# Two-layer modulated backbone with GLU convolution, block attention and convolutional feed-forward

A Trainium2 kernel in raw Bass, and a series of changes to it. Each change is traced through the code, then its result is given.

The kernel walks a list of phases (`ph`) and gives each engine its own program for them, so every order between engines comes from explicit semaphores. The weight matrices arrive as units: `sp` loads `raw`, the ACT and DVE `split` it into `w_hi` and `w_lo`, and `unit` on the PE multiplies them with split activations such as `a_hi`/`a_lo` or `z_hi`/`z_lo` into two alternating PSUM slots in banks 0 to 3, which the ACT evacuates. By default, banks 4 and 5 hold the averages of the norms in `misc`, counted by `norm_step`. The conditioning vectors are made by `ada_rows` as two-partition rows in banks 6 and 7, copied by the ACT to `ada_row`, and turned by `ada_turn` into columns 320 to 511 of bank 5. There `modulation` on the DVE reads them, and `mod_ready` then releases `pre_tiles` on the ACT.

## The inputs

The reference program's inputs, by name, type and shape:

~~~text
x: float32 [1, 1024, 1024]
c: float32 [1, 1024]
ctx: float32 [1, 256, 1024]
c_ctx: float32 [1024]
ada_w: float32 [2, 1024, 6144]
ada_b: float32 [2, 6144]
norm_g: float32 [2, 4, 1024]
ffn_w_up: float32 [2, 1024, 5632]
ffn_conv_w: float32 [2, 3, 5632]
ffn_conv_b: float32 [2, 5632]
ffn_w_down: float32 [2, 2816, 1024]
cm_w_in: float32 [1, 1024, 2048]
cm_b_in: float32 [1, 2048]
cm_dw_w: float32 [1, 31, 1024]
cm_dw_b: float32 [1, 1024]
cm_ln_g: float32 [1, 1024]
cm_ln_b: float32 [1, 1024]
cm_w_out: float32 [1, 1024, 1024]
cm_b_out: float32 [1, 1024]
attn_w_qkv: float32 [1, 1024, 1536]
attn_sink: float32 [1, 16]
attn_w_o: float32 [1, 1024, 1024]
gm_w_in: float32 [0, 1024, 4096]
gm_b_in: float32 [0, 4096]
gm_ln_g: float32 [0, 2048]
gm_ln_b: float32 [0, 2048]
gm_w_s: float32 [0, 16, 128, 128]
gm_b_s: float32 [0, 16, 128]
gm_w_out: float32 [0, 2048, 1024]
~~~

## The kernel

This version passes the check below. Parts that the changes do not touch are left out, as marked.

~~~python
from contextlib import ExitStack
import numpy as np
import concourse.bass as bass
from concourse import mybir
ALU = mybir.AluOpType
ACT = mybir.ActivationFunctionType
F32 = mybir.dt.float32
F32R = mybir.dt.float32r
BF16 = mybir.dt.bfloat16
AX_X = mybir.AxisListType.X
ds = bass.ds
P = 128
D = 1024
KT = D // P
LAT, CTX = 1024, 256
TOK = LAT + CTX
FFN = 2816
FT = FFN // P
CW = 31
PAD = CW // 2
N_EVEN, N_ODD = CW // 2 + 2, CW // 2
HD = 64
NQ, NKV = 16, 4
QPK = NQ // NKV
BLK = 128
NB = LAT // BLK
NEG = -1e30
EPS = 1e-6
GROUPS = [(0, 8), (8, 7), (15, 7)]
N_MOD = 48
ADA_FIRST = 8
ADA_PER = (3, 2)
assert ADA_FIRST + KT * sum(ADA_PER) == N_MOD
ZC = PAD + LAT + PAD + CTX + PAD
CC = LAT + PAD + CTX
LAG = 5
VEC = {}
def _vec_layout():
    at = 0
    for name, n in (("ada_b0", 48), ("ada_b1", 48), ("norm_g", 64), ("cmb_in", 16), ("dw_w", 8 * CW), ("dw_b", 8),
                    ("ln_g", 8), ("ln_b", 8), ("b_out", 8), ("cond", 16), ("sink", 16),
                    ("cw0", 4 * 2 * FT), ("cw1", 4 * 2 * FT)):
        VEC[name] = (at, n)
        at += n
    return at
NV = _vec_layout()
def stream_units():
    at, out = 0, {}
    for name, n in (("glu", 16), ("cm_out", 8), ("ffn0", 68), ("qkv", 12), ("w_o", 8), ("ffn1", 68)):
        out[name] = at
        at += n
    return out, at
UNIT_AT, N_UNITS = stream_units()
def plan():
    A, B = dict(t0=0, n=640), dict(t0=640, n=640)
# ... lines 56 to 127 left out
def backbone(nc, xT, wstream, adastream, vec, consts, bconsts, rope, out):
    ph, n_pairs = plan()
    with ExitStack() as ctx:
        at = [(nc.sbuf_base + 31) // 32 * 32]
        def take(nbytes):
            a = at[0]
            at[0] += (nbytes + 31) // 32 * 32
            assert at[0] <= nc.sbuf_usable_end, at[0]
            return a
        def sb(name, shape, dt, offset):
            return nc.alloc_sbuf_tensor_at(name, shape, dt, offset=offset)
# ... lines 139 to 149 left out
        z_lo = sb("z_lo", [P, 8, 640], F32R, rZ + 8 * 640 * 4)
        ug = sb("ug", [P, 648], F32, rF)
        uv = sb("uv", [P, 648], F32, rF + 2592)
        cg = sb("cg", [P, 640], F32, rF + 2 * 2592)
        cv = sb("cv", [P, 640], F32, rF + 2 * 2592 + 2560)
        dw_acc = sb("dw_acc", [P, CC - 640 + PAD], F32, rF + 2 * 2592)
        ada_row = sb("ada_row", [2, 2, 2 * P], F32, rF + 2 * 2592 + 2688)
        assert (CC - 640 + PAD) * 4 <= 2688 and 2 * 2592 + 2688 + 2048 <= 4 * 2592
        raw = sb("raw", [P, 2, KT, P], F32, rW)
        w_hi = sb("w_hi", [P, 2, KT, P], F32R, rW + 2 * KT * P * 4)
        w_lo = sb("w_lo", [P, 2, KT, P], F32R, rW + 4 * KT * P * 4)
        qs_hi = sb("qs_hi", [P, NQ, BLK], F32R, rA)
        qs_lo = sb("qs_lo", [P, NQ, BLK], F32R, rA + 8192)
        prob = [sb(f"prob{j}", [P, QPK, 5 * BLK], F32, rA + 16384 + 10240 * j) for j in range(2)]
# ... lines 164 to 178 left out
        def wide_ap(name, w):
            if name[:2] == "c_":
                return c[:, :, CC - 640:CC] if name == "c_tail" else c[:, :, 0:w]
            return wide[name][:, :, 0:w]
# ... lines 183 to 193 left out
        PS = ctx.enter_context(nc.psum_tensor("PS", [P, 8, 512], F32))
        def sem(name):
            return ctx.enter_context(nc.semaphore(name))
        loaded = [sem(f"loaded{j}") for j in range(2)]
        hi_ready, lo_ready = sem("hi_ready"), sem("lo_ready")
        unit_done, evacuated = sem("unit_done"), sem("evacuated")
        ada_begun = [sem(f"ada_begun{j}") for j in range(4)]
        ada_loaded = [sem(f"ada_loaded{j}") for j in range(3)]
        ada_used, mod_ready, cond_ready = sem("ada_used"), sem("mod_ready"), sem("cond_ready")
        row_ready, ada_turned = sem("row_ready"), sem("ada_turned")
        const_loaded, rope_loaded = sem("const_loaded"), sem("rope_loaded")
        h_loaded = [sem(f"h_loaded{n}") for n in range(2)]
        eps_set, pad_set = sem("eps_set"), sem("pad_set")
        norm_step = sem("norm_step")
        in_normed, in_modulated, in_hi, in_lo = sem("in_normed"), sem("in_modulated"), sem("in_hi"), sem("in_lo")
        glu_done, dw_even, dw_odd = sem("glu_done"), sem("dw_even"), sem("dw_odd")
# ... lines 210 to 222 left out
        def above_zero(value):
            return not isinstance(value, int) or value > 0
        def repeat(eng, n, body):
            body(0)
            if n > 1:
                with eng.Fori(1, n) as i:
                    body(i)
        def repeat_or_unroll(eng, n, body, unroll):
            if unroll:
                for i in range(n):
                    body(i)
            else:
                repeat(eng, n, body)
        def first_of(i):
            return isinstance(i, int) and i == 0
        def col(name, n):
            return vec_sb[:, ds(VEC[name][0] + n, 1)]
        def two(ap2, w):
            return ap2.rearrange("p (a b) -> p a b", a=2)
        def slot(j, w):
            return PS[:, 2 * j:2 * j + 2, 0:w // 2]
        def ada_sums(tile, n):
            return PS[:, 5, ds(512 - 4 * N_MOD + 2 * tile, 2 * n)]
        def misc(w, bank=4):
            return PS[:, bank:bank + 2, 0:w // 2]
        def segments(t0, w):
            out = []
            if t0 < LAT:
                out.append((0, min(w, LAT - t0), 0))
            if t0 + w > LAT:
                out.append((max(0, LAT - t0), min(w, t0 + w - LAT), 1))
            return out
        def c_parts(t0, w):
            return [(t0 + o + (PAD if cond else 0), o, n) for o, n, cond in segments(t0, w)]
        def wide_rms(ap, w):
            return ap.unsqueeze(1).to_broadcast([P, KT, w])
        def attn_keys(n):
            window = [b for b in (n - 1, n, n + 1) if 0 <= b < NB]
            masks = {2 + i: (mask_left if b < n else mask_right) for i, b in enumerate(window) if b != n}
            return [LAT // BLK, LAT // BLK + 1] + window, masks
        block = ctx.enter_context(nc.Block())
        @block.sync
        def _(sp):
# ... lines 266 to 268 left out
            for j in range(4):
                n = ADA_FIRST // 4
                if j == 1:
                    sp.dma_start(h[:, :, 0:640], xT[:, :, 0:640]).then_inc(h_loaded[0], 16)
                sp.dma_start(ada_first[:, n * j:n * j + n], adastream[n * j:n * j + n].rearrange("g p k n -> p g k n")).then_inc(ada_begun[j], 16)
            for x in ph:
                if "pairs" not in x:
                    continue
                first = UNIT_AT[x["units"]]
                def load(i, x=x, first=first):
                    q = x["q"] + i
                    for j in range(2):
                        if above_zero(2 * q + j - 1):
                            sp.wait_ge(lo_ready, 2 * q + j - 1)
                        sp.dma_start(raw[:, j], wstream[first + 2 * i + j]).then_inc(loaded[j], 16)
# ... lines 284 to 289 left out
        def _(pool):
            nc.gpsimd.memset(eps_t[:], EPS).then_inc(eps_set, 1)
            pool.wait_ge(ada_used, ADA_FIRST)
            for o in (0, PAD + LAT, 2 * PAD + LAT + CTX):
                last = nc.gpsimd.memset(z[:, :, o:o + PAD], 0.0)
            last.then_inc(pad_set, 1)
            for x in ph:
                if x["kind"] == "glu":
                    if x["chunk"]["t0"] == 0:
                        pool.wait_ge(in_lo, 4 * x["n"])
                    else:
                        pool.wait_ge(dw_even, N_EVEN * KT)
                        pool.wait_ge(mod_ready, 4)
                    def load(i, x=x, n=x["ada_per"], slots=ada_slot[x["chunk"]["t0"] > 0]):
                        for r in range(n):
                            if not first_of(i):
                                pool.wait_ge(ada_used, x["ada"] + n * (i - 1) + r + 1)
                            pool.dma_start(slots[r], adastream[x["ada"] + n * i + r]).then_inc(ada_loaded[r], 16)
                    repeat(pool, 8, load)
                if x["kind"] != "attn":
                    continue
                for g in range(16):
                    G = 16 * x["a"] + g
# ... lines 313 to 319 left out
        def _(act):
            A = nc.scalar.activation
            def split(q, j):
                if isinstance(q, int) and q >= n_pairs:
                    return
                act.wait_ge(loaded[j], 16 * q + 16)
                if above_zero(2 * q + j - 1):
                    act.wait_ge(unit_done, 2 * q + j - 1)
                A(w_hi[:, j], raw[:, j], ACT.Copy).then_inc(hi_ready, 1)
            def ada_rows_out(g):
                act.wait_ge(ada_used, g + 1)
                if above_zero(g - 1):
                    act.wait_ge(ada_turned, g - 1)
                A(ada_row[:, g % 2], PS[0:2, 6 + g % 2, 0:2 * P], ACT.Copy).then_inc(row_ready, 1)
            def squares(x, src, t):
                if above_zero(x["s"]):
                    act.wait_ge(norm_step, x["s"])
                if above_zero(x["n"]):
                    act.wait_ge(in_lo, 4 * x["n"])
                A(t, src, ACT.Square).then_inc(norm_step, 1)
            def root(s, w, bank=4):
                act.wait_ge(norm_step, s)
                A(two(rms[:, 0:w], w), misc(w, bank), ACT.Sqrt, bias=eps_t[:]).then_inc(norm_step, 1)
            def chunk_of(x):
                return x["chunk"]["t0"], x.get("w", x["chunk"]["n"])
            def pre_squares(x):
                t0, w = chunk_of(x)
                t, hs = wide_ap(x["t"], w), h[:, :, t0:t0 + w]
                if x["layer"] == 0 and x["which"] == 0:
                    act.wait_ge(h_loaded[t0 > 0], 16)
                if x["t"] == "c_tail":
                    act.wait_ge(ada_used, ADA_FIRST + KT * ADA_PER[0])
                if x["t"] == "o32" and x["r"]:
                    act.wait_ge(rope_step, 3 * x["r"])
                if above_zero(x["k"]):
                    act.wait_ge(k_lo, x["k"])
                if above_zero(x["v"]):
                    act.wait_ge(v_stored, x["v"])
                squares(x, hs, t)
            def high_part(x, t, m):
                act.wait_ge(in_modulated, 4 * x["n"] + m + 1)
                A(a_hi[:, 2 * m:2 * m + 2, 0:t.shape[2]], t[:, 2 * m:2 * m + 2], ACT.Copy).then_inc(in_hi, 1)
            def pre_tiles(x, m):
                t0, w = chunk_of(x)
                t = wide_ap(x["t"], w)
                act.wait_ge(in_normed, 4 * x["n"] + m + 1)
                if m == 0:
                    act.wait_ge(mod_ready, 2 if x["layer"] == 0 and x["which"] == 0 else 6)
                    last_reader = x["q"] - 4 if "hosted" in x else x["q"]
                    if above_zero(2 * last_reader):
                        act.wait_ge(unit_done, 2 * last_reader)
                for k in (2 * m, 2 * m + 1):
                    for o, n, cnd in segments(t0, w):
                        md = mod[x["layer"]][:, cnd, 24 * x["which"]:24 * x["which"] + 24]
                        last = A(t[:, k, o:o + n], t[:, k, o:o + n], ACT.Identity, scale=md[:, 8 + k:9 + k], bias=md[:, k:k + 1])
                last.then_inc(in_modulated, 1)
                high_part(x, t, m)
            def post_squares(x):
                w = x["chunk"]["n"]
                if x["y"] == "y4":
                    act.wait_ge(y_added, x["d"])
                else:
                    act.wait_ge(evacuated, 2 * x["q"])
                squares(x, wide_ap(x["y"], w), wide_ap(x["t"], w))
            def ln_squares(x):
                act.wait_ge(norm_step, x["s"] + 6)
                for co, o, n in c_parts(*chunk_of(x)):
                    last = A(wide["t3"][:, :, o:o + n], c[:, :, co:co + n], ACT.Square)
                last.then_inc(norm_step, 1)
            def store(x):
                t0, w = chunk_of(x)
                act.wait_ge(norm_step, x["s"] + 9)
                act.dma_start(out[:, :, t0:t0 + w], h[:, :, t0:t0 + w]).then_inc(stored, 16)
            act.wait_ge(const_loaded, 48)
            act.wait_ge(eps_set, 1)
            cond = vec_sb[:, VEC["cond"][0]:VEC["cond"][0] + 16].rearrange("p (k a) -> p k a", a=2)
            A(silu_c[:], cond, ACT.Silu).then_inc(cond_ready, 1)
            for x in ph:
                if "hosted" in x:
                    continue
                kind, q0, s, ch = x["kind"], x["q"], x["s"], x.get("chunk")
                if kind in ("pre", "post", "ln"):
                    t0, w = ch["t0"], x.get("w", ch["n"])
                if kind == "pre":
                    if "mod" in x:
                        ada_rows_out(0)
                    pre_squares(x)
                    if "mod" in x:
                        for g in range(1, ADA_FIRST // 2):
                            ada_rows_out(g)
                    root(s + 5, w)
                    if "mod" in x:
                        for g in range(ADA_FIRST // 2, ADA_FIRST):
                            ada_rows_out(g)
                            if g == ADA_FIRST - 2:
                                split(0, 0)
                                split(0, 1)
                        act.dma_start(h[:, :, 640:TOK], xT[:, :, 640:TOK]).then_inc(h_loaded[1], 16)
                    for m in range(4):
                        pre_tiles(x, m)
                if kind == "post":
                    post_squares(x)
                    root(s + 5, w)
# ... lines 423 to 441 left out
                if kind == "glu":
                    def body(i, x=x):
                        q, g = x["q"] + i, x["g"] + i
                        if above_zero(g):
                            act.wait_ge(glu_done, g)
                        act.wait_ge(unit_done, 2 * q + 1)
                        A(two(ug[:, 0:640], 640), slot(0, 640), ACT.Identity, bias=col("cmb_in", i)).then_inc(evacuated, 1)
                        split(q + 1, 0)
                        act.wait_ge(unit_done, 2 * q + 2)
                        A(two(uv[:, 0:640], 640), slot(1, 640), ACT.Sigmoid, bias=col("cmb_in", 8 + i)).then_inc(evacuated, 1)
                        split(q + 1, 1)
                        for r in range(x["ada_per"]):
                            g = x["ada"] + x["ada_per"] * i + r
                            act.wait_ge(ada_used, g + 1)
                            act.wait_ge(ada_turned, g - 1 if r else g)
                            A(ada_row[:, r % 2], PS[0:2, 6 + r % 2, 0:2 * P], ACT.Copy).then_inc(row_ready, 1)
                    repeat(act, 8, body)
                if kind == "lin":
                    w = ch["n"]
                    y = wide_ap(x["y"], w)
                    head, stats = x.get("head"), x.get("stats")
                    def body(i, x=x, w=w, y=y):
                        q = x["q"] + i
                        for j in range(2):
                            if not (x["after_glu"] and first_of(i) and j == 0):
                                split(q + j, 1 - j)
                            if head and j == 0 and i == 0:
                                post_squares(head)
                            if head and j == 0 and i == 1:
                                root(head["s"] + 5, w)
                            act.wait_ge(unit_done, 2 * q + j + 1)
                            dst = y[:, ds(2 * i + j, 1), 0:w].rearrange("p o (a b) -> p (o a) b", a=2)
                            if x["units"] == "cm_out":
                                A(dst, slot(j, w), ACT.Identity, bias=col("b_out", 2 * i + j)).then_inc(evacuated, 1)
                            else:
                                A(dst, slot(j, w), ACT.Copy).then_inc(evacuated, 1)
                        if stats and i == 1:
                            ln_squares(stats)
                        if stats and i == 3:
                            root(stats["s"] + 11, w)
                    if x["units"] == "w_o":
                        act.wait_ge(o_stored, 64)
                        if x["half"]:
                            act.wait_ge(unit_done, 2 * q0)
                        A(o_hi[:], o_out[x["half"]][:], ACT.Copy).then_inc(o_hi_ready, 1)
                    repeat_or_unroll(act, 4, body, head or stats)
                if kind == "ffn":
# ... lines 489 to 491 left out
                    for gi, (f0, nf) in enumerate(GROUPS):
                        def zh(p, i):
                            act.wait_ge(prod_done, p + 1)
                            A(z_hi[:, ds(i, 1), 0:n_out], cv[:, 0:n_out].unsqueeze(1), ACT.Copy).then_inc(zh_done, 1)
                        def up(i, q=q, p=p, d=d):
                            q, p = q + i, p + i
                            split(q, 1)
                            if above_zero(3 * p):
                                act.wait_ge(gate_conv, 3 * p)
                            if first_of(i):
                                if above_zero(d):
                                    act.wait_ge(y_added, d)
                            act.wait_ge(unit_done, 2 * q + 1)
                            A(two(ug[:, 0:w], w), slot(0, w), ACT.Copy).then_inc(evacuated, 1)
                            if not first_of(i):
                                zh(p - 1, i - 1)
                            split(q + 1, 0)
                            if above_zero(3 * p):
                                act.wait_ge(val_conv, 3 * p)
                            act.wait_ge(unit_done, 2 * q + 2)
                            A(two(uv[:, 0:w], w), slot(1, w), ACT.Copy).then_inc(evacuated, 1)
                            act.wait_ge(gate_conv, 3 * p + 3)
                            A(cg[:, 0:n_out], cg[:, 0:n_out], ACT.Silu).then_inc(silu_done, 1)
                            if head and gi == 0 and i == 0:
                                post_squares(head)
                            if head and gi == 0 and i == 3:
                                root(head["s"] + 5, head["chunk"]["n"])
# ... lines 519 to 521 left out
                        def down(i, q=q, p=p, d=d, gi=gi):
                            q = q + i
                            for j in range(2):
# ... lines 525 to 527 left out
                                if head and gi == 0 and first_of(i) and j == 0:
                                    act.wait_ge(norm_step, head["s"] + 9)
                                    if "store" in head:
                                        store(head)
                                act.wait_ge(unit_done, 2 * q + j + 1)
                                if gi == 0:
                                    dst = wide["y4"][:, ds(2 * i + j, 1), 0:n_out].rearrange("p o (a b) -> p (o a) b", a=2)
                                else:
                                    if above_zero(d + 2 * i + j - 1):
                                        act.wait_ge(y_added, d + 2 * i + j - 1)
                                    if first_of(i) and j == 0:
                                        act.wait_ge(zl_done, p)
                                    dst = two((ug, uv)[j][:, 0:n_out], n_out)
                                A(dst, slot(j, n_out), ACT.Copy).then_inc(evacuated, 1)
                            if tail and gi == 1 and i == 0:
                                pre_squares(tail)
                            if tail and gi == 1 and i == 2:
                                root(tail["s"] + 5, tail["w"])
                        if q + 4 == n_pairs:
# ... lines 547 to 553 left out
                if kind == "qkv":
# ... lines 555 to 559 left out
                    for i in range(x["pairs"]):
                        q = q0 + i
                        for j in range(2):
# ... lines 563 to 573 left out
                                act.wait_ge(k_lo, u["free"][1])
                            if u["free"] and u["free"][0] == "v_turned":
                                act.wait_ge(v_turned, u["free"][1])
                            if i == 0 and j == 0 and not head:
                                act.wait_ge(norm_step, s)
                            act.wait_ge(unit_done, 2 * q + j + 1)
                            A(two(rb[j][:, 0:w], w), slot(j, w), ACT.Copy).then_inc(evacuated, 1)
                        for j in range(2):
                            u = x["list"][2 * i + j]
                            g = 2 * u["tile"]
                            if u["kind"] == "k":
                                if u["roped"]:
                                    act.wait_ge(rope_step, 3 * u["r"] + 3)
                                else:
                                    act.wait_ge(evacuated, 2 * q + j + 1)
                                src = tb[j] if u["roped"] else rb[j]
                                A(ks[0:64, g, t0:t0 + w], src[0:64, 0:w], ACT.Copy)
                                A(ks[64:128, g + 1, t0:t0 + w], src[64:128, 0:w], ACT.Copy)
                                A(ks[0:64, g + 1, t0:t0 + w], src[64:128, 0:w], ACT.Copy).then_inc(k_hi, 1)
                            if u["kind"] == "v":
                                act.wait_ge(v_turned, u["v"] + 1)
                                A(v_sb[:, t0 // BLK:(t0 + w) // BLK, u["tile"] * P:(u["tile"] + 1) * P],
                                  PS[:, 6 + j, 0:w].rearrange("p (a b) -> p a b", b=P), ACT.Copy).then_inc(v_stored, 1)
                if kind == "attn":
                    a0, half = x["a"], x["half"]
                    def cut(g, part):
# ... lines 600 to 609 left out
                        A(qs_hi[dh:dh + 64, 4 * kv + part // 2:4 * kv + 4:2, :], qh[half][sh:sh + 64, 2 * kv:2 * kv + 2, cb:cb + BLK],
                          ACT.Copy, scale=HD ** -0.5).then_inc(qs_cut, 1)
                    for g in range(3):
                        for part in range(4):
                            cut(g, part)
                    for n in range(64 + LAG):
                        g, hh, m = n // QPK, n % QPK, n - LAG
                        if m >= 0:
# ... lines 618 to 623 left out
                            A(pT[:, 0:nk, m % QPK * BLK:(m % QPK + 1) * BLK],
                              PS[:, 4:6, :].rearrange("p a b -> p (a b)")[:, 0:nk * BLK].rearrange("p (a b) -> p a b", b=BLK),
                              ACT.Copy).then_inc(pT_ready, 1)
                        if n < 64:
                            N = 64 * a0 + n
# ... lines 629 to 632 left out
                            A(prob[g % 2][:, hh, 0:w], PS[:, 2 * (hh % 2):2 * (hh % 2) + 2, :].rearrange("p a b -> p (a b)")[:, 0:w],
                              ACT.Exp, bias=soft[:, 1, g % 2, hh:hh + 1], accum_out=soft[:, 2, g % 2, hh:hh + 1]).then_inc(exp_done, 1)
                            if hh == QPK - 1:
                                act.wait_ge(sink_shifted, 16 * a0 + g + 1)
# ... lines 637 to 641 left out
        def _(dve):
            TT, TS, STT = nc.vector.tensor_tensor, nc.vector.tensor_scalar, nc.vector.scalar_tensor_tensor
            def split(q, j):
                if isinstance(q, int) and q >= n_pairs:
                    return
                dve.wait_ge(hi_ready, 2 * q + j + 1)
                TT(w_lo[:, j], raw[:, j], w_hi[:, j].bitcast(F32), ALU.subtract).then_inc(lo_ready, 1)
            def sum_tiles(s, t):
                for i, n in enumerate((4, 2, 1)):
                    dve.wait_ge(norm_step, s + i)
                    TT(t[:, 0:n], t[:, 0:n], t[:, n:2 * n], ALU.add).then_inc(norm_step, 1)
            def invert(s, w):
                dve.wait_ge(norm_step, s)
                nc.vector.reciprocal(rms[:, 0:w], rms[:, 0:w]).then_inc(norm_step, 1)
            def modulation(x):
                l, f0, f1, ready = x["layer"], x["first"], x["last"], x["ready"]
                at_b, at_g = VEC[f"ada_b{l}"][0], VEC["norm_g"][0] + 32 * l
                dve.wait_ge(ada_turned, x["used"])
                for cnd in range(2):
                    sums = ada_sums(N_MOD * l + f0, f1 - f0).rearrange("p (f a) -> p a f", a=2)[:, cnd, :]
                    last = TT(mod[l][:, cnd, f0:f1], sums, vec_sb[:, at_b + f0:at_b + f1], ALU.add)
                last.then_inc(mod_ready, 1)
                dve.wait_ge(mod_ready, ready + 1)
                for cnd in range(2):
                    for which in range(2):
                        m = mod[l][:, cnd, 24 * which:24 * which + 24]
                        g = at_g + 16 * which
                        if f0 <= 24 * which + 8 < f1:
                            last = STT(m[:, 8:16], m[:, 8:16], 1.0, vec_sb[:, g:g + 8], ALU.add, ALU.mult)
                        if f0 <= 24 * which + 16 < f1:
                            last = TT(m[:, 16:24], m[:, 16:24], vec_sb[:, g + 8:g + 16], ALU.mult)
                last.then_inc(mod_ready, 1)
                dve.wait_ge(mod_ready, ready + 2)
            def pre_normed(x, m):
                t0, w = x["chunk"]["t0"], x["w"]
                dve.wait_ge(norm_step, x["s"] + 7)
                TT(wide_ap(x["t"], w)[:, 2 * m:2 * m + 2], h[:, 2 * m:2 * m + 2, t0:t0 + w],
                   rms[:, 0:w].unsqueeze(1).to_broadcast([P, 2, w]), ALU.mult).then_inc(in_normed, 1)
            def remainder(x, t, m):
                w = t.shape[2]
                dve.wait_ge(in_hi, 4 * x["n"] + m + 1)
                TT(a_lo[:, 2 * m:2 * m + 2, 0:w], t[:, 2 * m:2 * m + 2], a_hi[:, 2 * m:2 * m + 2, 0:w].bitcast(F32),
                   ALU.subtract).then_inc(in_lo, 1)
# ... lines 685 to 695 left out
            def ln_centre(x):
                t0, w = x["chunk"]["t0"], x["chunk"]["n"]
                dve.wait_ge(norm_step, x["s"] + 4)
                nc.vector.tensor_copy(two(rms[:, 0:w], w), misc(w)).then_inc(norm_step, 1)
                dve.wait_ge(norm_step, x["s"] + 5)
                for co, o, n in c_parts(t0, w):
                    last = TT(c[:, :, co:co + n], c[:, :, co:co + n], wide_rms(rms[:, o:o + n], n), ALU.subtract)
                last.then_inc(norm_step, 1)
            def post_scale(x):
                w = x["chunk"]["n"]
                y = wide_ap(x["y"], w)
                dve.wait_ge(norm_step, x["s"] + 7)
                TT(y, y, wide_rms(rms[:, 0:w], w), ALU.mult).then_inc(norm_step, 1)
# ... lines 709 to 719 left out
            for x in ph:
# ... lines 721 to 767 left out
                if kind == "glu":
# ... lines 769 to 771 left out
                    parts = [(PAD, 0, 640)] if first else [(PAD + 640, 0, LAT - 640), (2 * PAD + LAT, LAT - 640, CTX)]
                    def body(i, x=x, parts=parts, o0=o0, m=m):
                        q, g = x["q"] + i, x["g"] + i
                        if first_of(i):
                            dve.wait_ge(pad_set, 1)
                        dve.wait_ge(evacuated, 2 * q + 2)
                        for zo, o, n in parts:
                            last = TT(z[:, ds(i, 1), zo:zo + n], ug[:, o:o + n].unsqueeze(1), uv[:, o:o + n].unsqueeze(1), ALU.mult)
# ... lines 780 to 784 left out
                        for k in range(CW):
                            src, tap = z[:, ds(i, 1), o0 + k:o0 + k + m], col("dw_w", i * CW + k)
                            if k == 0:
                                TS(even, src, tap, col("dw_b", i), ALU.mult, ALU.add).then_inc(dw_even, 1)
                            elif k == 1:
                                if above_zero(N_EVEN * g):
# ... lines 791 to 829 left out
                if kind == "ffn":
# ... lines 831 to 835 left out
                    for gi, (f0, nf) in enumerate(GROUPS):
                        def zl(p, i):
                            dve.wait_ge(zh_done, p + 1)
                            TT(z_lo[:, ds(i, 1), 0:n_out], cv[:, 0:n_out].unsqueeze(1), z_hi[:, ds(i, 1), 0:n_out].bitcast(F32),
                               ALU.subtract).then_inc(zl_done, 1)
# ... lines 841 to 860 left out
                        def up(i, q=q, p=p, f0=f0):
# ... lines 862 to 875 left out
                            dve.wait_ge(val_conv, 3 * p + 3)
                            TT(cv[:, 0:n_out], cg[:, 0:n_out], cv[:, 0:n_out], ALU.mult).then_inc(prod_done, 1)
                            if head and gi == 0:
                                if i == 1:
# ... lines 880 to 892 left out
                        def down(i, q=q, d=d, gi=gi):
                            q = q + i
                            for j in range(2):
                                split(q + j, 1 - j)
                                if gi:
                                    dve.wait_ge(evacuated, 2 * q + j + 1)
                                    if gi == 2:
                                        dve.wait_ge(y_added, d + 2 * i + j - 7)
                                    yk = wide["y4"][:, ds(2 * i + j, 1), 0:n_out]
                                    TT(yk, (ug, uv)[j][:, 0:n_out].unsqueeze(1), yk, ALU.add).then_inc(y_added, 1)
                            if tail and gi == 1 and i == 1:
                                sum_tiles(tail["s"] + 1, wide_ap(tail["t"], tail["w"]))
# ... lines 905 to 917 left out
                if kind == "qkv":
# ... lines 919 to 922 left out
                    for i in range(x["pairs"]):
# ... lines 924 to 926 left out
                        for j in range(2):
# ... lines 928 to 930 left out
                            if u["roped"]:
                                dve.wait_ge(evacuated, 2 * q + j + 1)
                                if above_zero(u["k"]):
                                    dve.wait_ge(k_hi, u["k"])
                                    dve.wait_ge(k_lo, u["k"])
                                if above_zero(r3):
                                    dve.wait_ge(rope_step, r3)
                                TT(tb[j][:, 0:w], rb[j][:, 0:w], rope_sb[:, 0, t0:t0 + w], ALU.mult).then_inc(rope_step, 1)
                                dve.wait_ge(rot_done, u["r"] + 1)
                                dve.wait_ge(rope_step, r3 + 1)
                                TT(rb[j][:, 0:w], PS[:, 4 + j, 0:w], rope_sb[:, 1, t0:t0 + w], ALU.mult).then_inc(rope_step, 1)
                                dve.wait_ge(rope_step, r3 + 2)
                                dst = tb[j][:, 0:w] if u["kind"] == "k" else qh[t0 // 512][:, u["tile"], 0:w]
                                TT(dst, tb[j][:, 0:w], rb[j][:, 0:w], ALU.add).then_inc(rope_step, 1)
                            if u["kind"] == "k":
                                dve.wait_ge(k_hi, u["k"] + 1)
# ... lines 947 to 958 left out
                if kind == "attn":
                    a0, half = x["a"], x["half"]
                    def cut(g, part):
                        dve.wait_ge(qs_cut, 64 * a0 + 4 * g + part + 1)
                        cb, kv = (g // 4) * BLK, g % 4
                        sh = part // 2 * 64
                        dh = sh if part % 2 == 0 else 64 - sh
                        heads = slice(4 * kv + part // 2, 4 * kv + 4, 2)
                        STT(qs_lo[dh:dh + 64, heads, :], qh[half][sh:sh + 64, 2 * kv:2 * kv + 2, cb:cb + BLK], HD ** -0.5,
                            qs_hi[sh:sh + 64, heads, :].bitcast(F32), ALU.mult, ALU.subtract).then_inc(qs_ready, 1)
# ... lines 969 to 971 left out
                    for n in range(64 + LAG + 3):
                        g, hh, H = n // QPK, n % QPK, (n - LAG - 4) // 2
                        if H >= 0 and (n - LAG) % 2 == 0:
                            tile, cb = H // 2 % 4 * 2 + H % 2, H // 8 * BLK
                            dve.wait_ge(pv_done, 32 * a0 + H + 1)
                            nc.vector.tensor_copy(o_out[half][0:64, tile, cb:cb + BLK], PS[0:64, 6 + H % 2, 0:BLK])
                            nc.vector.tensor_copy(o_out[half][64:128, tile, cb:cb + BLK], PS[0:64, 6 + H % 2, BLK:2 * BLK]).then_inc(o_stored, 1)
                        if n < 64:
                            N, G = 64 * a0 + n, 16 * a0 + g
# ... lines 981 to 1011 left out
        def _(pe):
            MM = nc.tensor.matmul
            def unit(q, j, hi, lo, w, tiles, before_last=None):
                pe.wait_ge(lo_ready, 2 * q + j + 1)
                if above_zero(2 * q + j - 1):
                    pe.wait_ge(evacuated, 2 * q + j - 1)
                n = w // 2
                for k in range(tiles):
                    if k == tiles - 1 and before_last:
                        before_last()
                    for p_, (wt, mv) in enumerate(((w_hi, hi), (w_hi, lo), (w_lo, hi))):
                        for m in range(2):
                            last = MM(PS[:, 2 * j + m, 0:n], wt[:, j, k, :], mv[:, k, m * n:(m + 1) * n],
                                      start=(k == 0 and p_ == 0), stop=(k == tiles - 1 and p_ == 2))
                last.then_inc(unit_done, 1)
            def average(s, t0_ap, w, bank=4):
                pe.wait_ge(norm_step, s)
                n = w // 2
                for m in range(2):
                    last = MM(PS[:, bank + m, 0:n], ones, t0_ap[:, m * n:(m + 1) * n], start=True, stop=True)
                last.then_inc(norm_step, 1)
            def ada_rows(g, weights, b):
                for k in range(KT):
                    last = MM(PS[0:2, 6 + b, 0:2 * P], silu_c[:, k, :], weights[:, k, :], start=(k == 0), stop=(k == KT - 1))
                last.then_inc(ada_used, 1)
            def ada_turn(g, b):
                pe.wait_ge(row_ready, g + 1)
                for r in range(2):
                    last = MM(ada_sums(2 * g + r, 1), ada_row[:, b, r * P:(r + 1) * P], ident[0:2, 0:2], start=True, stop=True)
                last.then_inc(ada_turned, 1)
            pe.wait_ge(const_loaded, 48)
            pe.wait_ge(cond_ready, 1)
            for x in ph:
                if "hosted" in x:
                    continue
                kind, q0, s, ch = x["kind"], x["q"], x["s"], x.get("chunk")
                if kind in ("pre", "post", "ln"):
                    t0, w = ch["t0"], x.get("w", ch["n"])
                if kind == "ada":
                    for g in range(ADA_FIRST):
                        if g % 2 == 0:
                            pe.wait_ge(ada_begun[g // 2], 16)
                        if above_zero(g - 1):
                            pe.wait_ge(row_ready, g - 1)
                        ada_rows(g, ada_first[:, g], g % 2)
                        if g == ADA_FIRST // 2:
                            pe.wait_ge(norm_step, x["pre"]["s"] + 6)
                        if g:
                            ada_turn(g - 1, (g - 1) % 2)
                        if g == ADA_FIRST // 2 - 1:
                            average(x["pre"]["s"] + 4, wide_ap(x["pre"]["t"], x["pre"]["w"])[:, 0], x["pre"]["w"])
                    ada_turn(ADA_FIRST - 1, (ADA_FIRST - 1) % 2)
                if kind in ("pre", "post") and "mod" not in x:
                    average(s + 4, wide_ap(x["t"], w)[:, 0], w)
                if kind == "ln" and "stats_hosted" not in x:
                    average(s + 3, wide["t3"][:, 0], w)
                    average(s + 10, wide["t3"][:, 0], w)
                if kind in ("glu", "ffn", "qkv"):
                    pe.wait_ge(in_lo, 4 * x["n"])
                if kind == "glu":
                    def body(i, x=x):
                        for j in range(2):
                            unit(x["q"] + i, j, a_hi, a_lo, 640, KT)
                        for r, slot_r in enumerate(ada_slot[x["chunk"]["t0"] > 0]):
                            before = KT if x["chunk"]["t0"] > 0 else 0
                            pe.wait_ge(ada_loaded[r], 16 * (i + 1 + before))
                            g = x["ada"] + x["ada_per"] * i + r
                            if r > 1:
                                pe.wait_ge(row_ready, g - 1)
                            ada_rows(g, slot_r, r % 2)
                            if r:
                                ada_turn(g - 1, (r - 1) % 2)
                        ada_turn(x["ada"] + x["ada_per"] * (i + 1) - 1, (x["ada_per"] - 1) % 2)
                    repeat(pe, 8, body)
                if kind == "lin":
                    if x["units"] == "cm_out":
                        pe.wait_ge(in_lo, 4 * x["n"])
                    else:
                        pe.wait_ge(o_lo_ready, x["half"] + 1)
# ... lines 1091 to 1106 left out
                        def up(i, q=q, w=x["w"]):
                            if head and gi == 0 and i == 3:
                                average(head["s"] + 4, wide_ap(head["t"], head["chunk"]["n"])[:, 0], head["chunk"]["n"])
                            for j in range(2):
                                unit(q + i, j, a_hi, a_lo, w, KT)
                        repeat_or_unroll(pe, nf, up, head and gi == 0)
                        q, p = q + nf, p + nf
                        def z_whole(p=p):
                            pe.wait_ge(zl_done, p)
                        def down(i, q=q, p=p, nf=nf, n=ch["n"]):
                            if tail and gi == 1 and i == 2:
                                average(tail["s"] + 4, wide_ap(tail["t"], tail["w"])[:, 0], tail["w"])
                            for j in range(2):
                                if first_of(i) and j == 0:
                                    pe.wait_ge(zl_done, p - 1)
                                unit(q + i, j, z_hi, z_lo, n, nf, z_whole if first_of(i) and j == 0 else None)
                        repeat_or_unroll(pe, 4, down, tail and gi == 1)
                        q += 4
                if kind == "qkv":
                    w, t0 = ch["n"], ch["t0"]
                    head = x.get("head")
                    for i in range(x["pairs"]):
# ... lines 1129 to 1133 left out
                        for j in range(2):
                            u = x["list"][2 * i + j]
                            pe.wait_ge(evacuated, 2 * q + j + 1)
                            if u["roped"]:
                                if above_zero(3 * (u["r"] - 1)):
                                    pe.wait_ge(rope_step, 3 * (u["r"] - 1))
                                MM(PS[:, 4 + j, 0:w], rot, rb[j][:, 0:w], start=True, stop=True).then_inc(rot_done, 1)
                            if u["kind"] == "v":
                                if above_zero(u["v"] - 1):
# ... lines 1143 to 1220 left out
def tiles_of(w, cols):
    k = w.shape[0] // P
    v = w.reshape(k, P, w.shape[1] // P, P)
    return [v[:, :, f, :].transpose(1, 0, 2) for f in cols]
def kernel(**inputs):
# ... lines 1226 to 1229 left out
    def ffn_units(l):
        up, down = x["ffn_w_up"][l], x["ffn_w_down"][l]
        dv = down.reshape(FT, P, KT, P)
        units = []
        for f0, nf in GROUPS:
            for f in range(f0, f0 + nf):
                units += tiles_of(up, [f, FT + f])
            rows = list(range(f0, f0 + nf)) + [f0] * (8 - nf)
            units += [dv[rows][:, :, n, :].transpose(1, 0, 2) for n in range(KT)]
        return units
# ... lines 1240 to 1248 left out
    def cols(v):
        return np.ascontiguousarray(v.reshape(-1, P).T)
    def conv_cols(l):
        taps = np.stack([*x["ffn_conv_w"][l], x["ffn_conv_b"][l]])
        return taps.reshape(4, 2 * FT, P).transpose(2, 1, 0).reshape(P, -1)
# ... lines 1254 to 1264 left out
    args = [nc.dram_tensor(k, v.shape, mybir.dt.from_np(v.dtype), kind="ExternalInput").ap() for k, v in arrays.items()]
    out = nc.dram_tensor("out", (P, KT, LAT), F32, kind="ExternalOutput").ap()
# ... lines 1267 to 1271 left out
~~~

## The check

Each version is built for the chip and then run in the instruction-level simulator with its race detector on. The run must end, and the outputs must be finite and agree with the reference within bounds. A version can fail by a data race (a PSUM bank conflict among them), a semaphore race, a deadlock, NaN or inf, wrong values, a read of memory that it has not written, or a refusal by the build. The simulator fills memory that was never written with NaN and refuses most reads of bytes that still belong to an earlier tile.

## Change 1, to the kernel above

~~~diff
--- before.py
+++ after.py
@@ -242,7 +242,7 @@
         def slot(j, w):
             return PS[:, 2 * j:2 * j + 2, 0:w // 2]
         def ada_sums(tile, n):
-            return PS[:, 5, ds(512 - 4 * N_MOD + 2 * tile, 2 * n)]
+            return PS[:, 6, ds(512 - 4 * N_MOD + 2 * tile, 2 * n)]
         def misc(w, bank=4):
             return PS[:, bank:bank + 2, 0:w // 2]
         def segments(t0, w):
~~~

The change moves the columns that `ada_sums` addresses from PSUM bank 5 to bank 6, at the same offsets. Two things are to be checked: whether each column of `ada_sums` keeps its value in bank 6 from its `ada_turn` until `modulation` reads it, and whether the waits order the accesses of the PE, ACT and DVE to bank 6, which `ada_rows` also writes.

`ada_sums` now covers columns 320 to 511 of bank 6, while `ada_rows` with `b` = 0 writes columns 0 to 255 there. By the Trainium skill's page "PSUM — Partial Sum Buffer", a `start` clears written bits over the bank but no data. Each `ada_turn` matmul is a complete group, and the PE finishes the eight matmuls of `ada_rows` before the next turn. Each column therefore keeps its value.

At g = 2 the PE runs `ada_rows` into bank 6, which takes `ada_used` to 3, and then `ada_turn(1, 1)`. That turn needs only `row_ready` at 2, given by `ada_rows_out(1)`; it writes columns 324 to 327 of bank 6 on all partitions and raises `ada_turned` to 2.

On the ACT, `ada_rows_out(2)` waits for `ada_used` at 3 and, by `act.wait_ge(ada_turned, g - 1)`, for `ada_turned` at 1, then reads bank 6 on partitions 0 and 1. Both counts stand before `ada_turn(1, 1)` has run. Nothing orders the PE write and the ACT read in that bank and quadrant, and disjoint columns do not excuse them.

Verdict: it fails with a data race.

Result: the version failed with a data race.

~~~text
PsumBankConflict: PSUM bank conflict (core 0): Activation READ(PS) and the earlier PE WRITE(PS) both use PSUM bank 6, partitions 0-31, and nothing orders them: the earlier instruction is PE instruction #28 and engine Activation is only synchronized with PE instructions through #26. Two engines may not access one 2048-byte PSUM bank within the same 32-partition quadrant at the same time, reads included and whether or not their bytes overlap (here partitions 0-127 on PE and 0-1 on Activation): the bank is one single-ported RAM per partition and the hardware does not arbitrate. On trn2 the NEFF runs to completion and NRT reports TRAINIUM_NC_ERROR_TYPE_PSUM_COLLISION (NRT_EXEC_COMPLETED_WITH_ERR, code 1004), a colliding read can return corrupted data and a colliding Activation or DVE write is mostly dropped; measured for every pairing of a PE write, an Activation read or write and a DVE read or write in one block, clean across quadrants and across banks. Order the two with a semaphore wait, or put them on different banks. (neuron-cc's scheduler fences such pairs, in a pass concourse does not run; Tile serializes the accesses to each PSUM bank.)
[cut]
~~~

## Change 2, to the kernel above

This one passes the check and is taken as given; a later change starts from it.

~~~diff
--- before.py
+++ after.py
@@ -200,7 +200,6 @@
         ada_begun = [sem(f"ada_begun{j}") for j in range(4)]
         ada_loaded = [sem(f"ada_loaded{j}") for j in range(3)]
         ada_used, mod_ready, cond_ready = sem("ada_used"), sem("mod_ready"), sem("cond_ready")
-        row_ready, ada_turned = sem("row_ready"), sem("ada_turned")
         const_loaded, rope_loaded = sem("const_loaded"), sem("rope_loaded")
         h_loaded = [sem(f"h_loaded{n}") for n in range(2)]
         eps_set, pad_set = sem("eps_set"), sem("pad_set")
@@ -242,7 +241,7 @@
         def slot(j, w):
             return PS[:, 2 * j:2 * j + 2, 0:w // 2]
         def ada_sums(tile, n):
-            return PS[:, 5, ds(512 - 4 * N_MOD + 2 * tile, 2 * n)]
+            return PS[:, 6, ds(512 - 4 * N_MOD + 2 * tile, 2 * n)]
         def misc(w, bank=4):
             return PS[:, bank:bank + 2, 0:w // 2]
         def segments(t0, w):
@@ -326,11 +325,6 @@
                 if above_zero(2 * q + j - 1):
                     act.wait_ge(unit_done, 2 * q + j - 1)
                 A(w_hi[:, j], raw[:, j], ACT.Copy).then_inc(hi_ready, 1)
-            def ada_rows_out(g):
-                act.wait_ge(ada_used, g + 1)
-                if above_zero(g - 1):
-                    act.wait_ge(ada_turned, g - 1)
-                A(ada_row[:, g % 2], PS[0:2, 6 + g % 2, 0:2 * P], ACT.Copy).then_inc(row_ready, 1)
             def squares(x, src, t):
                 if above_zero(x["s"]):
                     act.wait_ge(norm_step, x["s"])
@@ -401,19 +395,11 @@
                 if kind in ("pre", "post", "ln"):
                     t0, w = ch["t0"], x.get("w", ch["n"])
                 if kind == "pre":
-                    if "mod" in x:
-                        ada_rows_out(0)
                     pre_squares(x)
-                    if "mod" in x:
-                        for g in range(1, ADA_FIRST // 2):
-                            ada_rows_out(g)
                     root(s + 5, w)
                     if "mod" in x:
-                        for g in range(ADA_FIRST // 2, ADA_FIRST):
-                            ada_rows_out(g)
-                            if g == ADA_FIRST - 2:
-                                split(0, 0)
-                                split(0, 1)
+                        split(0, 0)
+                        split(0, 1)
                         act.dma_start(h[:, :, 640:TOK], xT[:, :, 640:TOK]).then_inc(h_loaded[1], 16)
                     for m in range(4):
                         pre_tiles(x, m)
@@ -450,11 +436,6 @@
                         act.wait_ge(unit_done, 2 * q + 2)
                         A(two(uv[:, 0:640], 640), slot(1, 640), ACT.Sigmoid, bias=col("cmb_in", 8 + i)).then_inc(evacuated, 1)
                         split(q + 1, 1)
-                        for r in range(x["ada_per"]):
-                            g = x["ada"] + x["ada_per"] * i + r
-                            act.wait_ge(ada_used, g + 1)
-                            act.wait_ge(ada_turned, g - 1 if r else g)
-                            A(ada_row[:, r % 2], PS[0:2, 6 + r % 2, 0:2 * P], ACT.Copy).then_inc(row_ready, 1)
                     repeat(act, 8, body)
                 if kind == "lin":
                     w = ch["n"]
@@ -656,7 +637,7 @@
             def modulation(x):
                 l, f0, f1, ready = x["layer"], x["first"], x["last"], x["ready"]
                 at_b, at_g = VEC[f"ada_b{l}"][0], VEC["norm_g"][0] + 32 * l
-                dve.wait_ge(ada_turned, x["used"])
+                dve.wait_ge(ada_used, x["used"])
                 for cnd in range(2):
                     sums = ada_sums(N_MOD * l + f0, f1 - f0).rearrange("p (f a) -> p a f", a=2)[:, cnd, :]
                     last = TT(mod[l][:, cnd, f0:f1], sums, vec_sb[:, at_b + f0:at_b + f1], ALU.add)
@@ -1030,15 +1011,12 @@
                 for m in range(2):
                     last = MM(PS[:, bank + m, 0:n], ones, t0_ap[:, m * n:(m + 1) * n], start=True, stop=True)
                 last.then_inc(norm_step, 1)
-            def ada_rows(g, weights, b):
-                for k in range(KT):
-                    last = MM(PS[0:2, 6 + b, 0:2 * P], silu_c[:, k, :], weights[:, k, :], start=(k == 0), stop=(k == KT - 1))
+            def ada_columns(g, weights):
+                for r in range(2):
+                    for k in range(KT):
+                        last = MM(ada_sums(2 * g + r, 1), weights[:, k, r * P:(r + 1) * P], silu_c[:, k, :],
+                                  start=(k == 0), stop=(k == KT - 1))
                 last.then_inc(ada_used, 1)
-            def ada_turn(g, b):
-                pe.wait_ge(row_ready, g + 1)
-                for r in range(2):
-                    last = MM(ada_sums(2 * g + r, 1), ada_row[:, b, r * P:(r + 1) * P], ident[0:2, 0:2], start=True, stop=True)
-                last.then_inc(ada_turned, 1)
             pe.wait_ge(const_loaded, 48)
             pe.wait_ge(cond_ready, 1)
             for x in ph:
@@ -1051,16 +1029,9 @@
                     for g in range(ADA_FIRST):
                         if g % 2 == 0:
                             pe.wait_ge(ada_begun[g // 2], 16)
-                        if above_zero(g - 1):
-                            pe.wait_ge(row_ready, g - 1)
-                        ada_rows(g, ada_first[:, g], g % 2)
-                        if g == ADA_FIRST // 2:
-                            pe.wait_ge(norm_step, x["pre"]["s"] + 6)
-                        if g:
-                            ada_turn(g - 1, (g - 1) % 2)
+                        ada_columns(g, ada_first[:, g])
                         if g == ADA_FIRST // 2 - 1:
                             average(x["pre"]["s"] + 4, wide_ap(x["pre"]["t"], x["pre"]["w"])[:, 0], x["pre"]["w"])
-                    ada_turn(ADA_FIRST - 1, (ADA_FIRST - 1) % 2)
                 if kind in ("pre", "post") and "mod" not in x:
                     average(s + 4, wide_ap(x["t"], w)[:, 0], w)
                 if kind == "ln" and "stats_hosted" not in x:
@@ -1076,12 +1047,7 @@
                             before = KT if x["chunk"]["t0"] > 0 else 0
                             pe.wait_ge(ada_loaded[r], 16 * (i + 1 + before))
                             g = x["ada"] + x["ada_per"] * i + r
-                            if r > 1:
-                                pe.wait_ge(row_ready, g - 1)
-                            ada_rows(g, slot_r, r % 2)
-                            if r:
-                                ada_turn(g - 1, (r - 1) % 2)
-                        ada_turn(x["ada"] + x["ada_per"] * (i + 1) - 1, (x["ada_per"] - 1) % 2)
+                            ada_columns(g, slot_r)
                     repeat(pe, 8, body)
                 if kind == "lin":
                     if x["units"] == "cm_out":
~~~

## Change 3, on top of change 2

This one passes the check and is taken as given; a later change starts from it.

~~~diff
--- before.py
+++ after.py
@@ -153,8 +153,7 @@
         cg = sb("cg", [P, 640], F32, rF + 2 * 2592)
         cv = sb("cv", [P, 640], F32, rF + 2 * 2592 + 2560)
         dw_acc = sb("dw_acc", [P, CC - 640 + PAD], F32, rF + 2 * 2592)
-        ada_row = sb("ada_row", [2, 2, 2 * P], F32, rF + 2 * 2592 + 2688)
-        assert (CC - 640 + PAD) * 4 <= 2688 and 2 * 2592 + 2688 + 2048 <= 4 * 2592
+        assert (CC - 640 + PAD) * 4 <= 2 * 2592
         raw = sb("raw", [P, 2, KT, P], F32, rW)
         w_hi = sb("w_hi", [P, 2, KT, P], F32R, rW + 2 * KT * P * 4)
         w_lo = sb("w_lo", [P, 2, KT, P], F32R, rW + 4 * KT * P * 4)
~~~

## Change 4, to the kernel above

~~~diff
--- before.py
+++ after.py
@@ -239,8 +239,13 @@
             return vec_sb[:, ds(VEC[name][0] + n, 1)]
         def two(ap2, w):
             return ap2.rearrange("p (a b) -> p a b", a=2)
+        def n_parts(w):
+            return 1 if w <= 512 else 2
+        def parted(ap2, w):
+            return ap2.rearrange("p (a b) -> p a b", a=n_parts(w))
         def slot(j, w):
-            return PS[:, 2 * j:2 * j + 2, 0:w // 2]
+            a = n_parts(w)
+            return PS[:, 2 * j:2 * j + a, 0:w // a]
         def ada_sums(tile, n):
             return PS[:, 5, ds(512 - 4 * N_MOD + 2 * tile, 2 * n)]
         def misc(w, bank=4):
@@ -445,10 +450,10 @@
                         if above_zero(g):
                             act.wait_ge(glu_done, g)
                         act.wait_ge(unit_done, 2 * q + 1)
-                        A(two(ug[:, 0:640], 640), slot(0, 640), ACT.Identity, bias=col("cmb_in", i)).then_inc(evacuated, 1)
+                        A(parted(ug[:, 0:640], 640), slot(0, 640), ACT.Identity, bias=col("cmb_in", i)).then_inc(evacuated, 1)
                         split(q + 1, 0)
                         act.wait_ge(unit_done, 2 * q + 2)
-                        A(two(uv[:, 0:640], 640), slot(1, 640), ACT.Sigmoid, bias=col("cmb_in", 8 + i)).then_inc(evacuated, 1)
+                        A(parted(uv[:, 0:640], 640), slot(1, 640), ACT.Sigmoid, bias=col("cmb_in", 8 + i)).then_inc(evacuated, 1)
                         split(q + 1, 1)
                         for r in range(x["ada_per"]):
                             g = x["ada"] + x["ada_per"] * i + r
@@ -470,7 +475,7 @@
                             if head and j == 0 and i == 1:
                                 root(head["s"] + 5, w)
                             act.wait_ge(unit_done, 2 * q + j + 1)
-                            dst = y[:, ds(2 * i + j, 1), 0:w].rearrange("p o (a b) -> p (o a) b", a=2)
+                            dst = y[:, ds(2 * i + j, 1), 0:w].rearrange("p o (a b) -> p (o a) b", a=n_parts(w))
                             if x["units"] == "cm_out":
                                 A(dst, slot(j, w), ACT.Identity, bias=col("b_out", 2 * i + j)).then_inc(evacuated, 1)
                             else:
@@ -502,14 +507,14 @@
                                 if above_zero(d):
                                     act.wait_ge(y_added, d)
                             act.wait_ge(unit_done, 2 * q + 1)
-                            A(two(ug[:, 0:w], w), slot(0, w), ACT.Copy).then_inc(evacuated, 1)
+                            A(parted(ug[:, 0:w], w), slot(0, w), ACT.Copy).then_inc(evacuated, 1)
                             if not first_of(i):
                                 zh(p - 1, i - 1)
                             split(q + 1, 0)
                             if above_zero(3 * p):
                                 act.wait_ge(val_conv, 3 * p)
                             act.wait_ge(unit_done, 2 * q + 2)
-                            A(two(uv[:, 0:w], w), slot(1, w), ACT.Copy).then_inc(evacuated, 1)
+                            A(parted(uv[:, 0:w], w), slot(1, w), ACT.Copy).then_inc(evacuated, 1)
                             act.wait_ge(gate_conv, 3 * p + 3)
                             A(cg[:, 0:n_out], cg[:, 0:n_out], ACT.Silu).then_inc(silu_done, 1)
                             if head and gi == 0 and i == 0:
@@ -531,13 +536,13 @@
                                         store(head)
                                 act.wait_ge(unit_done, 2 * q + j + 1)
                                 if gi == 0:
-                                    dst = wide["y4"][:, ds(2 * i + j, 1), 0:n_out].rearrange("p o (a b) -> p (o a) b", a=2)
+                                    dst = wide["y4"][:, ds(2 * i + j, 1), 0:n_out].rearrange("p o (a b) -> p (o a) b", a=n_parts(n_out))
                                 else:
                                     if above_zero(d + 2 * i + j - 1):
                                         act.wait_ge(y_added, d + 2 * i + j - 1)
                                     if first_of(i) and j == 0:
                                         act.wait_ge(zl_done, p)
-                                    dst = two((ug, uv)[j][:, 0:n_out], n_out)
+                                    dst = parted((ug, uv)[j][:, 0:n_out], n_out)
                                 A(dst, slot(j, n_out), ACT.Copy).then_inc(evacuated, 1)
                             if tail and gi == 1 and i == 0:
                                 pre_squares(tail)
@@ -577,7 +582,7 @@
                             if i == 0 and j == 0 and not head:
                                 act.wait_ge(norm_step, s)
                             act.wait_ge(unit_done, 2 * q + j + 1)
-                            A(two(rb[j][:, 0:w], w), slot(j, w), ACT.Copy).then_inc(evacuated, 1)
+                            A(parted(rb[j][:, 0:w], w), slot(j, w), ACT.Copy).then_inc(evacuated, 1)
                         for j in range(2):
                             u = x["list"][2 * i + j]
                             g = 2 * u["tile"]
@@ -1015,12 +1020,13 @@
                 pe.wait_ge(lo_ready, 2 * q + j + 1)
                 if above_zero(2 * q + j - 1):
                     pe.wait_ge(evacuated, 2 * q + j - 1)
-                n = w // 2
+                parts = n_parts(w)
+                n = w // parts
                 for k in range(tiles):
                     if k == tiles - 1 and before_last:
                         before_last()
                     for p_, (wt, mv) in enumerate(((w_hi, hi), (w_hi, lo), (w_lo, hi))):
-                        for m in range(2):
+                        for m in range(parts):
                             last = MM(PS[:, 2 * j + m, 0:n], wt[:, j, k, :], mv[:, k, m * n:(m + 1) * n],
                                       start=(k == 0 and p_ == 0), stop=(k == tiles - 1 and p_ == 2))
                 last.then_inc(unit_done, 1)
~~~

The change makes `unit` write a result of at most 512 columns into one PSUM bank instead of two halves, and `slot` and its readers follow through `n_parts`. Two things are to be checked: whether every reader of a unit's result uses the width and partition that `unit` wrote, and whether each matmul of up to 512 columns fits one bank and covers all of `mv`.

`unit` takes `n_parts(w)` from its width: 640 columns become two parts of 320 in banks `2 * j` and `2 * j + 1`, and 512 or fewer become one part in bank `2 * j`. `slot(j, w)` derives the same count, so it names exactly those banks and columns. The readers in `glu`, `lin`, `ffn` and `qkv` shape their destinations by `parted` or `a=n_parts(...)` with the width that they give to `slot`. Both operands are [128, 1, w] or [128, 2, w // 2], and no reader touches the second bank of a one-part unit. `average`, `misc` and `root` keep their halves among themselves.

One part has at most 512 FP32 columns, which is one 2 KiB bank, the limit for a matmul on the Trainium skill's page "PSUM — Partial Sum Buffer". The slices `m * n:(m + 1) * n` run over 0 to w for one part and over both halves for two. Each `m` has its own bank, so its `start` clears no other part's bits. `last` still gives one `unit_done` per unit, and `evacuated` at `2 * q + j - 1` still frees the slot.

Verdict: it passes the check.

Result: the version passed the check.

## Change 5, to the kernel above

~~~diff
--- before.py
+++ after.py
@@ -656,7 +656,7 @@
             def modulation(x):
                 l, f0, f1, ready = x["layer"], x["first"], x["last"], x["ready"]
                 at_b, at_g = VEC[f"ada_b{l}"][0], VEC["norm_g"][0] + 32 * l
-                dve.wait_ge(ada_turned, x["used"])
+                dve.wait_ge(ada_used, x["used"])
                 for cnd in range(2):
                     sums = ada_sums(N_MOD * l + f0, f1 - f0).rearrange("p (f a) -> p a f", a=2)[:, cnd, :]
                     last = TT(mod[l][:, cnd, f0:f1], sums, vec_sb[:, at_b + f0:at_b + f1], ALU.add)
~~~

The change makes `modulation` wait for `ada_used` instead of `ada_turned` to reach `x["used"]`. Two things are to be checked: whether the `ada_turn` matmuls into the columns that `modulation` reads are complete once `ada_used` has that value, and whether the PE has no write to bank 5 in flight while the DVE reads `ada_sums`.

`ada_used` rises on the last matmul of `ada_rows`, while the sums are written to `ada_sums` by `ada_turn`. The first `modulation` serves `pre_tiles` of layer 0, which reads `md` columns 0 to 15: tiles 0 to 15 of the `ADA_FIRST` = 8 groups, columns 320 to 351 of bank 5. In the PE's loop the turns lag. When `ada_rows` for g = 7 takes `ada_used` to 8, turns 0 to 5 are behind it; `ada_turn(6, 0)` follows, then `ada_turn(7, 1)`.

Turn 7 waits for `row_ready` at 8. That increment is `ada_rows_out(7)` on the ACT, which itself waits for `ada_used` at 8. The DVE's wait is met at the same count, so it reads columns 348 to 351 while their row has still to be copied. Nothing has written those columns.

The second place fails too: turns 6 and 7 write bank 5 on all partitions, unordered against the DVE's read of it. The unwritten columns are met first, because the read already fails on its own contents while turn 7 waits for its row. On a chip, stale data would enter `mod`.

Verdict: it reads memory that it has not written, or goes out of bounds.

Result: the version read memory that it had not written, or went out of bounds.

~~~text
RuntimeError: Attempt to read data for psum tensor PS (id: 1) accessed memory that's partially uninitialized
~~~

## Change 6, on top of change 3

~~~diff
--- before.py
+++ after.py
@@ -240,7 +240,7 @@
         def slot(j, w):
             return PS[:, 2 * j:2 * j + 2, 0:w // 2]
         def ada_sums(tile, n):
-            return PS[:, 6, ds(512 - 4 * N_MOD + 2 * tile, 2 * n)]
+            return PS[:, 5, ds(512 - 4 * N_MOD + 2 * tile, 2 * n)]
         def misc(w, bank=4):
             return PS[:, bank:bank + 2, 0:w // 2]
         def segments(t0, w):
~~~

The change moves `ada_sums` from PSUM bank 6 back to bank 5, with `ada_columns` still accumulating there directly. Two things are to be checked: whether `root` has finished reading `misc` in bank 5 before `ada_columns` writes that bank again, and whether the matmuls of `average` and `ada_columns` keep to disjoint columns and never clear bits inside an open accumulation group.

`average` follows `ada_columns` for g = 3, writes columns 0 to 319 of banks 4 and 5, and takes `norm_step` to s + 5. On the ACT, `root(s + 5, w)` waits for that count and reads `misc` in both banks on all partitions; `norm_step` reaches s + 6 only when it is done. Meanwhile the PE goes on to g = 4, where its one wait is `pe.wait_ge(ada_begun[g // 2], 16)`. No line there asks for s + 6.

Tiles 8 and 9 are columns 336 to 339, so sixteen matmuls write bank 5 while `root` may be reading it. The Trainium skill's page "PSUM — Partial Sum Buffer" counts such accesses by bank and 32-partition quadrant, whatever the columns, and here all four quadrants are shared.

With `w` at 640, `average` keeps to columns 0 to 319, and `ada_columns` keeps to 320 to 511. The matmul of `average` into bank 5 is a whole group, issued after the chains of g = 3 have ended, and later `start` flags clear bits but no data. The sums are safe; the unordered PE write and ACT read of bank 5 are the fault.

Verdict: it fails with a data race.

Result: the version failed with a data race.

~~~text
PsumBankConflict: PSUM bank conflict (core 0): Activation READ(PS) and the earlier PE WRITE(PS) both use PSUM bank 5, partitions 0-31, and nothing orders them: the earlier instruction is PE instruction #76 and engine Activation is only synchronized with PE instructions through #66. Two engines may not access one 2048-byte PSUM bank within the same 32-partition quadrant at the same time, reads included and whether or not their bytes overlap (here partitions 0-127 on PE and 0-127 on Activation): the bank is one single-ported RAM per partition and the hardware does not arbitrate. On trn2 the NEFF runs to completion and NRT reports TRAINIUM_NC_ERROR_TYPE_PSUM_COLLISION (NRT_EXEC_COMPLETED_WITH_ERR, code 1004), a colliding read can return corrupted data and a colliding Activation or DVE write is mostly dropped; measured for every pairing of a PE write, an Activation read or write and a DVE read or write in one block, clean across quadrants and across banks. Order the two with a semaphore wait, or put them on different banks. (neuron-cc's scheduler fences such pairs, in a pass concourse does not run; Tile serializes the accesses to each PSUM bank.)
[cut]
~~~
